# A change to a kernel

A Trainium2 kernel in Tile. Each change is traced through the code before it is run; then its result is given, and at the end why.

## The inputs

From the reference program:

~~~python
D_MODEL = 1024
BATCH = 1
SEQ = 1024
DEPTH = 1
HGRN_EXPAND = 128
HGRN_WIDTH = D_MODEL
HGRN_HEADS = HGRN_WIDTH // HGRN_EXPAND
HGRN_HEAD_V = HGRN_WIDTH // HGRN_HEADS
HGRN_CHUNK = 16
POOL_WINDOWS = (2, 4, 8, 16)
POOL_GROUPS = len(POOL_WINDOWS)
POOL_WIDTH = D_MODEL
POOL_GROUP_DIM = POOL_WIDTH // POOL_GROUPS
D_FF = 4 * D_MODEL
IN_COLS = 4 * HGRN_WIDTH + POOL_WIDTH + 2 * D_MODEL
DEEPNORM_ALPHA = (2.0 * DEPTH) ** 0.25
DEEPNORM_BETA = (8.0 * DEPTH) ** -0.25
LN_EPS = 1e-5
RMS_EPS = 1e-6
kernel_name = "hgrn2_multiscale_pool_gated_hybrid_deepnorm"
_drawn_inputs = setup_inputs
def setup_inputs(seed: int = 0) -> dict:
    key = jax.random.key(seed)
    ks = jax.random.split(key, 15)
    f32 = jnp.float32
    nrm = lambda k, s: jax.random.normal(k, s, f32)
    return {
        "x": nrm(ks[0], (BATCH, SEQ, D_MODEL)),
        "w_in": nrm(ks[1], (DEPTH, D_MODEL, IN_COLS)) * D_MODEL ** -0.5,
        "lb_logits": nrm(ks[2], (DEPTH + 1, HGRN_WIDTH)) * 0.5,
        "hgrn_norm_g": 1.0 + 0.05 * nrm(ks[3], (DEPTH, HGRN_WIDTH)),
        "w_a": nrm(ks[4], (DEPTH, HGRN_WIDTH, D_MODEL)) * HGRN_WIDTH ** -0.5,
        "w_pool": nrm(ks[5], (DEPTH, POOL_GROUPS, POOL_GROUP_DIM, POOL_GROUP_DIM)) * POOL_GROUP_DIM ** -0.5,
        "pool_scale": 1.0 + 0.05 * nrm(ks[6], (DEPTH, POOL_WIDTH)),
        "w_out": nrm(ks[7], (DEPTH, D_MODEL, D_MODEL)) * (D_MODEL ** -0.5) * DEEPNORM_BETA,
        "ln1_g": 1.0 + 0.05 * nrm(ks[8], (DEPTH, D_MODEL)),
        "ln1_b": 0.02 * nrm(ks[9], (DEPTH, D_MODEL)),
        "w_up": nrm(ks[10], (DEPTH, D_MODEL, D_FF)) * D_MODEL ** -0.5,
        "w_down": nrm(ks[11], (DEPTH, D_FF, D_MODEL)) * (D_FF ** -0.5) * DEEPNORM_BETA,
        "ln2_g": 1.0 + 0.05 * nrm(ks[12], (DEPTH, D_MODEL)),
        "ln2_b": 0.02 * nrm(ks[13], (DEPTH, D_MODEL)),
    }
def setup_inputs(seed=0):
    import zlib
    import numpy as np
    out = dict(_drawn_inputs(seed))
    spreads = {}
    factors = {'lb_logits': 6.24, 'hgrn_norm_g': 8.0, 'pool_scale': 4.593, 'ln1_b': 2.727, 'ln2_b': 2.755}
    for name, (base, spread) in spreads.items():
        noise = np.random.default_rng([zlib.crc32(name.encode()), seed]).standard_normal(out[name].shape)
        drawn = base * np.exp(spread * noise) if base else spread * noise
        out[name] = __import__('jax').numpy.asarray(drawn.astype(out[name].dtype))
    for name, factor in factors.items():
        out[name] = (out[name] * factor).astype(out[name].dtype)
    return out
~~~

## The kernel

This version passes the check below.

~~~python
import math
from contextlib import ExitStack, nullcontext
import concourse.bass as bass
import concourse.tile as tile
from concourse import mybir
from concourse.masks import make_identity
from concourse._compat import with_exitstack
F32 = mybir.dt.float32
F32R = mybir.dt.float32r
U32 = mybir.dt.uint32
AF = mybir.ActivationFunctionType
ALU = mybir.AluOpType
_TC = dict(schedule_with_timeline_sim=True)
P = 128
S = 1024
D = 1024
FF = 4096
KT = D // P
HEADS = 8
HALF = 512
CH = HALF // P
SUB = 16
NB = HALF // SUB
HALO = 16
WINDOWS = (2, 4, 8, 16)
ALPHA = 2.0 ** 0.25
LN_EPS = 1e-5
RMS_EPS = 1e-6
QSCALE = float(P) ** -0.5
PSUM = bass.MemoryType.PSUM
@with_exitstack
def tile_hybrid_block(
    ctx: ExitStack,
    tc: tile.TileContext,
    x: bass.AP,
    w_in: bass.AP,
    lb_logits: bass.AP,
    hgrn_norm_g: bass.AP,
    w_a: bass.AP,
    w_pool: bass.AP,
    pool_scale: bass.AP,
    w_out: bass.AP,
    ln1_g: bass.AP,
    ln1_b: bass.AP,
    w_up: bass.AP,
    w_down: bass.AP,
    ln2_g: bass.AP,
    ln2_b: bass.AP,
    out: bass.AP,
):
    nc = tc.nc
    V, A, G, PE = nc.vector, nc.scalar, nc.gpsimd, nc.tensor
    x2, out2 = x[0], out[0]
    w_in, w_a, w_out, w_up, w_down, w_pool = (
        t[0] for t in (w_in, w_a, w_out, w_up, w_down, w_pool)
    )
    const = ctx.enter_context(tc.tile_pool(name="const", bufs=1))
    act = ctx.enter_context(tc.tile_pool(name="act", bufs=42))
    wp = ctx.enter_context(tc.tile_pool(name="wp", bufs=3))
    rows = ctx.enter_context(tc.tile_pool(name="rows", bufs=8))
    pp = ctx.enter_context(tc.tile_pool(name="pp", bufs=4, space=PSUM))
    seq = [0]
    def nm(s):
        seq[0] += 1
        return f"{s}_{seq[0]}"
    def act_tile():
        return act.tile([P, HALF], F32R, tag="act", name=nm("act"))
    def ps_tile(tag="pj", bufs=4):
        return pp.tile([P, HALF], F32, tag=tag, name=nm("ps_" + tag), bufs=bufs)
    def f(t):
        return t.bitcast(F32)
    def load_weight(src, shape, pool=None, tag="", bufs=3, urgent=True):
        n = shape[0] * shape[1]
        pool = pool or wp
        with tc.high_priority() if urgent else nullcontext():
            raw = wp.tile([P, 1024], F32, tag="raw", name=nm("raw"), bufs=2)
            hi = pool.tile([P, 1024], F32R, tag=tag + "wh", name=nm("wh"), bufs=bufs)
            lo = pool.tile([P, 1024], F32R, tag=tag + "wl", name=nm("wl"), bufs=bufs)
            nc.sync.dma_start(out=raw[:, :n].rearrange("p (a b) -> p a b", b=shape[1]), in_=src)
            A.copy(hi[:, :n], raw[:, :n])
            V.tensor_sub(lo[:, :n], raw[:, :n], f(hi[:, :n]))
        return tuple(t[:, :n].rearrange("p (a b) -> p a b", b=shape[1]) for t in (hi, lo))
    def load_cols(src, c0, kt=KT, ncols=P, **kw):
        return load_weight(src[:, c0 : c0 + ncols].rearrange("(k p) c -> p k c", p=P), (kt, ncols), **kw)
    def load_rows(src, r0, **kw):
        return load_weight(src[r0 : r0 + P, :].rearrange("p (k c) -> p k c", c=HALF), (2, HALF), **kw)
    def mm3(ps, terms):
        n = len(terms)
        for i, (wh, wl, xh, xl) in enumerate(terms):
            PE.matmul(ps, wh, xh, start=i == 0, stop=False)
            PE.matmul(ps, wh, xl, start=False, stop=False)
            PE.matmul(ps, wl, xh, start=False, stop=i == n - 1)
    def split_act(src):
        hi, lo = act_tile(), act_tile()
        A.copy(hi, src)
        V.tensor_sub(lo, src, f(hi))
        return hi, lo
    ident = const.tile([P, P], F32, name="ident")
    make_identity(nc, ident)
    cmask = const.tile([P, P], F32, name="cmask")
    G.memset(cmask, 1.0)
    G.affine_select(
        out=cmask, in_=cmask, compare_op=ALU.is_ge, fill=0.0, base=0,
        pattern=[[1, P]], channel_multiplier=-1,
    )
    starts = const.tile([P, NB, SUB], F32, name="starts")
    G.memset(starts, 0.0)
    G.memset(starts[:, :, 0:1], 1.0)
    eps_rms = const.tile([P, 1], F32, name="eps_rms")
    G.memset(eps_rms, RMS_EPS)
    eps_ln = const.tile([P, 1], F32, name="eps_ln")
    G.memset(eps_ln, LN_EPS)
    inv_n = const.tile([P, HALO], F32, name="inv_n")
    for i in range(HALO):
        G.memset(inv_n[:, i : i + 1], 1.0 / (i + 1))
    att = [const.tile([P, CH, P], F32, name=f"att{i}") for i in range(2)]
    for t in att:
        G.memset(t, 0.0)
    xh = [[None] * KT for _ in range(2)]
    xl = [[None] * KT for _ in range(2)]
    def split_x(u, rt, th, tl, step=CH, banks=False):
        for k in range(KT):
            th[u][k], tl[u][k] = act_tile(), act_tile()
        for c0 in range(0, CH, step):
            w = slice(c0 * P, (c0 + step) * P)
            for k in range(KT):
                ps = ps_tile("hg" if k % 2 and banks else "tr", 2)
                for c in range(c0, c0 + step):
                    PE.transpose(ps[:, c * P : (c + 1) * P], rt[c][:, k * P : (k + 1) * P], ident)
                A.copy(th[u][k][:, w], ps[:, w])
                V.tensor_sub(tl[u][k][:, w], ps[:, w], f(th[u][k][:, w]))
    rt = []
    for t in range(8):
        rt.append(rows.tile([P, D], F32, tag="rows", name=nm("xr")))
        nc.sync.dma_start(out=rt[t], in_=x2[t * P : (t + 1) * P, :])
        if t == 0:
            early = {D: load_cols(w_in, D, urgent=False)}
    split_x(0, rt[:CH], xh, xl, 2, True)
    early[0] = load_cols(w_in, 0, urgent=False)
    split_x(1, rt[CH:], xh, xl, CH, True)
    prm_r = const.tile([32, P], F32, name="prm_r")
    nc.sync.dma_start(out=prm_r[0:16, :], in_=lb_logits.rearrange("l (j p) -> (l j) p", p=P))
    nc.sync.dma_start(out=prm_r[16:24, :], in_=hgrn_norm_g[0].rearrange("(j p) -> j p", p=P))
    nc.sync.dma_start(out=prm_r[24:32, :], in_=pool_scale[0].rearrange("(j p) -> j p", p=P))
    prm = const.tile([P, 32], F32, name="prm")
    ps = ps_tile("tr", 2)
    PE.transpose(ps[:, 0:32], prm_r, ident[0:32, 0:32])
    V.tensor_copy(prm, ps[:, 0:32])
    g_col, pscale = prm[:, 16:24], prm[:, 24:32]
    lb = const.tile([P, 8], F32, name="lb")
    one_lb = const.tile([P, 8], F32, name="one_lb")
    e01 = const.tile([P, 16], F32, name="e01")
    V.tensor_max(lb, prm[:, 0:8], prm[:, 8:16])
    V.tensor_sub(e01[:, 0:8], prm[:, 0:8], lb)
    V.tensor_sub(e01[:, 8:16], prm[:, 8:16], lb)
    A.activation(e01, e01, AF.Exp)
    V.tensor_add(lb, e01[:, 0:8], e01[:, 8:16])
    V.reciprocal(lb, lb)
    V.tensor_mul(lb, lb, e01[:, 0:8])
    V.tensor_scalar(one_lb, lb, -1.0, 1.0, ALU.mult, ALU.add)
    with tc.tile_pool(name="tmp", bufs=1) as tmp:
        def tt(tag, bufs=1):
            return tmp.tile([P, HALF], F32, tag=tag, name=nm(tag), bufs=bufs)
        def tw(tag, bufs=1):
            return tmp.tile([P, HALO + HALF], F32, tag=tag, name=nm(tag), bufs=bufs)
        def small(tag, shape, bufs=2):
            return tmp.tile(shape, F32, tag=tag, name=nm(tag), bufs=bufs)
        def project(c0, evac):
            wh, wl = early[c0] if c0 in early else load_cols(w_in, c0)
            for u in range(2):
                ps = ps_tile()
                n = HALF // 2 if c0 == D and u == 0 else HALF
                for w in (slice(i, i + n) for i in range(0, HALF, n)):
                    mm3(ps[:, w], [(wh[:, k], wl[:, k], xh[u][k][:, w], xl[u][k][:, w]) for k in range(KT)])
                with tc.high_priority():
                    evac(u, ps)
        def head_inputs(h):
            fs, qs, og = [], [], []
            def ev_f(u, ps):
                t = tw("sig", 4)[:, :HALF]
                A.activation(t, ps, AF.Sigmoid)
                V.tensor_scalar(t, t, one_lb[:, h : h + 1], lb[:, h : h + 1], ALU.mult, ALU.add)
                fs.append(t)
            def ev_q(u, ps):
                t = tt("q", 3)
                A.activation(t, ps, AF.Sigmoid)
                V.scalar_tensor_tensor(t, ps, QSCALE, t, ALU.mult, ALU.mult)
                qs.append(t)
            def ev_og(u, ps):
                t = tt("og", 3)
                A.activation(t, ps, AF.Sigmoid)
                og.append(t)
            project(1 * D + h * P, ev_f)
            project(0 * D + h * P, ev_q)
            project(3 * D + h * P, ev_og)
            return fs, qs, og
        def pair_values(h):
            ws = [
                load_weight(
                    w_in[k4 * P : (k4 + 4) * P, 2 * D + h * P : 2 * D + (h + 2) * P].rearrange("(k p) c -> p k c", p=P),
                    (4, 2 * P),
                )
                for k4 in (0, 4)
            ]
            vs = []
            for u in range(2):
                v = tmp.tile([P, CH, 2, P], F32, tag="v", name=nm("v"), bufs=3)
                vs.append(v)
                for c2 in range(0, CH, 2):
                    ps = ps_tile()
                    for c in range(2):
                        w = slice((c2 + c) * P, (c2 + c + 1) * P)
                        mm3(ps[:, c * 2 * P : (c + 1) * 2 * P], [
                            (xh[u][k][:, w], xl[u][k][:, w], *(wt[:, k % 4] for wt in ws[k // 4])) for k in range(KT)
                        ])
                    with tc.high_priority():
                        A.copy(v[:, c2 : c2 + 2].rearrange("p c h d -> p (c h d)"), ps)
            return vs
        def blk(t):
            return t.rearrange("p (b s) -> p b s", s=SUB)
        def pair(t):
            return t.rearrange("p (b e s) -> p b e s", e=2, s=SUB)
        def half64(t, e):
            return t.rearrange("p (c e b s) -> p c e b s", e=2, b=2, s=2 * SUB)[:, :, e]
        def bc(a, shape):
            return a.unsqueeze(len(a.shape)).to_broadcast(shape)
        def hgrn(h, u, ft, q, v, og, state):
            fd = tt("tA")
            V.tensor_tensor_scan(fd, starts.rearrange("p b s -> p (b s)"), ft, 1.0, ALU.max, ALU.mult)
            V.tensor_scalar(ft, ft, -1.0, 1.0, ALU.mult, ALU.add)
            k = ft
            r = tt("tC")
            V.reciprocal(r, fd)
            T = small("T", [P, NB])
            G.tensor_copy(T, blk(fd)[:, :, SUB - 1])
            T2 = T.rearrange("p (b e) -> p b e", e=2)
            p32 = small("p32", [P, CH, 4])
            p32f = p32.rearrange("p c b -> p (c b)")
            G.tensor_mul(p32f, T2[:, :, 0], T2[:, :, 1])
            p64 = small("p64", [P, CH, 2])
            p32p = p32f.rearrange("p (b e) -> p b e", e=2)
            G.tensor_mul(p64.rearrange("p c e -> p (c e)"), p32p[:, :, 0], p32p[:, :, 1])
            dec = small("dec", [P, CH])
            G.tensor_mul(dec, p64[:, :, 0], p64[:, :, 1])
            eq = small("eq", [P, CH, 4])
            G.memset(eq[:, :, 0:1], 1.0)
            G.tensor_copy(eq[:, :, 1], p32[:, :, 0])
            G.tensor_copy(eq[:, :, 2], p64[:, :, 0])
            G.tensor_mul(eq[:, :, 3], p64[:, :, 0], p32[:, :, 2])
            ek = small("ek", [P, CH, 4])
            G.memset(ek[:, :, 3:4], 1.0)
            G.tensor_copy(ek[:, :, 2], p32[:, :, 3])
            G.tensor_copy(ek[:, :, 1], p64[:, :, 1])
            G.tensor_mul(ek[:, :, 0], p64[:, :, 1], p32[:, :, 1])
            V.tensor_mul(q, q, fd)
            kc = tt("tD")
            V.tensor_mul(kc, k, r)
            kr = tt("tE")
            V.tensor_mul(blk(kr), blk(kc), bc(T, [P, NB, SUB]))
            V.tensor_copy(pair(kc)[:, :, 0], pair(kr)[:, :, 0])
            qc = tt("tF")
            V.tensor_copy(pair(qc)[:, :, 1], pair(q)[:, :, 1])
            V.tensor_mul(
                pair(qc)[:, :, 0], pair(q)[:, :, 0],
                bc(pair(r)[:, :, 0, SUB - 1], [P, NB // 2, SUB]),
            )
            V.tensor_mul(pair(q)[:, :, 1], pair(q)[:, :, 1], bc(T2[:, :, 0], [P, NB // 2, SUB]))
            V.tensor_mul(pair(kr)[:, :, 0], pair(kr)[:, :, 0], bc(T2[:, :, 1], [P, NB // 2, SUB]))
            q64 = tmp.tile([P, CH, 2, 32], F32, tag="q64", name=nm("q64"))
            k64 = tmp.tile([P, CH, 2, 32], F32, tag="k64", name=nm("k64"))
            V.tensor_copy(q64[:, :, 0], half64(q, 1)[:, :, 0])
            V.tensor_mul(q64[:, :, 1], half64(q, 1)[:, :, 1], bc(p32[:, :, 2], [P, CH, 32]))
            V.tensor_copy(k64[:, :, 1], half64(kr, 0)[:, :, 1])
            V.tensor_mul(k64[:, :, 0], half64(kr, 0)[:, :, 0], bc(p32[:, :, 1], [P, CH, 32]))
            qi = tt("tA")
            b32 = lambda t: t.rearrange("p (b s) -> p b s", s=32)
            V.tensor_mul(b32(qi), b32(q), bc(eq.rearrange("p c b -> p (c b)"), [P, 16, 32]))
            ke = tt("tC")
            V.tensor_mul(b32(ke), b32(kr), bc(ek.rearrange("p c b -> p (c b)"), [P, 16, 32]))
            pt = ps_tile("tr", 2)
            for c in range(CH):
                PE.transpose(pt[:, c * P : (c + 1) * P], ke[:, c * P : (c + 1) * P], ident)
            ket = tt("tH")
            A.copy(ket, pt)
            ds = ps_tile("hg", 2)
            for c in range(CH):
                PE.matmul(ds[:, c * P : (c + 1) * P], ket[:, c * P : (c + 1) * P], v[:, c, h % 2], start=True, stop=True)
            st = tt("st", 2)
            for c in range(CH):
                o = st[:, c * P : (c + 1) * P]
                if state is None and c == 0:
                    V.tensor_copy(o, ds[:, 0:P])
                else:
                    prev = state[:, 3 * P :] if c == 0 else st[:, (c - 1) * P : c * P]
                    V.scalar_tensor_tensor(o, prev, dec[:, c : c + 1], ds[:, c * P : (c + 1) * P], ALU.mult, ALU.add)
            sc = ps_tile("hg", 2)
            for c in range(CH):
                w = slice(c * P, (c + 1) * P)
                PE.matmul(sc[:, w], kc[:, w], qc[:, w], start=True, stop=True)
            for c in range(CH):
                PE.matmul(
                    sc[0:64, c * P + 64 : (c + 1) * P],
                    k64[:, c].rearrange("p a b -> p (a b)"),
                    q64[:, c].rearrange("p a b -> p (a b)"),
                    start=True, stop=True,
                )
            for c in range(CH):
                for b in (0, 2):
                    lo = c * P + b * 32
                    PE.matmul(
                        sc[b * 32 : b * 32 + 32, lo + 32 : lo + 64],
                        kr[:, lo : lo + 32], q[:, lo + 32 : lo + 64], start=True, stop=True,
                    )
            at = att[(2 * h + u) % 2]
            V.copy_predicated(
                at, cmask.bitcast(U32).unsqueeze(1).to_broadcast([P, CH, P]),
                sc.rearrange("p (c t) -> p c t", t=P),
            )
            o = ps_tile("hg", 2)
            for c in range(CH):
                w = slice(c * P, (c + 1) * P)
                first = state is None and c == 0
                PE.matmul(o[:, w], at[:, c], v[:, c, h % 2], start=True, stop=first)
                if not first:
                    prev = state[:, 3 * P :] if c == 0 else st[:, (c - 1) * P : c * P]
                    PE.matmul(o[:, w], qi[:, w], prev, start=False, stop=True)
            ss = small("ss", [P, CH])
            on = tt("tH")
            for c in range(CH):
                w = slice(c * P, (c + 1) * P)
                A.activation(on[:, w], o[:, w], AF.Square, accum_out=ss[:, c : c + 1])
            A.activation(ss, ss, AF.Sqrt, bias=eps_rms, scale=1.0 / P)
            V.reciprocal(ss, ss)
            for c in range(CH):
                w = slice(c * P, (c + 1) * P)
                A.activation(on[:, w], o[:, w], AF.Copy, scale=ss[:, c : c + 1])
            pt = ps_tile("tr", 2)
            for c in range(CH):
                PE.transpose(pt[:, c * P : (c + 1) * P], on[:, c * P : (c + 1) * P], ident)
            V.scalar_tensor_tensor(og, pt, g_col[:, h : h + 1], og, ALU.mult, ALU.mult)
            return st, split_act(og)
        m = [None] * 8
        def apply_w_a(hp, parts):
            ws = [load_rows(w_a, (hp + i) * P) for i in range(2)]
            for j in range(8):
                if m[j] is None:
                    m[j] = rows.tile([P, S], F32, tag="rows", name=nm("m"))
            for u in range(2):
                for j in range(8):
                    ps = ps_tile()
                    mm3(ps, [
                        (*(w[:, j // CH, j % CH * P : (j % CH + 1) * P] for w in ws[i]), *parts[hp + i][u])
                        for i in range(2)
                    ])
                    mu = m[j][:, u * HALF : (u + 1) * HALF]
                    if hp == 0:
                        A.copy(mu, ps)
                    else:
                        V.tensor_add(mu, mu, ps)
        nxt = head_inputs(0)
        vs_nxt = pair_values(0)
        parts = {}
        for h in range(HEADS):
            fs, qs, og = nxt
            if h % 2 == 0:
                vs = vs_nxt
            state, parts[h] = None, []
            for u in range(2):
                state, hl = hgrn(h, u, fs[u], qs[u], vs[u], og[u], state)
                parts[h].append(hl)
            if h + 1 < HEADS:
                nxt = head_inputs(h + 1)
                if h % 2:
                    vs_nxt = pair_values(h + 1)
            if h >= 2 and h % 2 == 0:
                apply_w_a(h - 2, parts)
        def pool_inputs(g):
            pv = [[None, None], [None, None]]
            for i in range(2):
                def ev_pv(u, ps):
                    t = tw("sig", 4)
                    if u == 0:
                        G.memset(t[:, 0:HALO], 0.0)
                    else:
                        G.tensor_copy(t[:, 0:HALO], pv[i][0][:, HALF:])
                    A.copy(t[:, HALO:], ps)
                    pv[i][u] = t
                project(4 * D + (2 * g + i) * P, ev_pv)
            return pv
        pv = pool_inputs(0)
        apply_w_a(6, parts)
        merged = [[None] * KT for _ in range(2)]
        for g, win in enumerate(WINDOWS):
            if g:
                pv = pool_inputs(g)
            pl = [[None, None], [None, None]]
            for u in range(2):
                for i in range(2):
                    cur = pv[i][u]
                    for lev in range(g + 1):
                        s = 1 << lev
                        nx = tw("tA" if lev % 2 == 0 else "tC")
                        lo = 2 * s - 1
                        V.tensor_add(nx[:, lo:], cur[:, lo:], cur[:, lo - s : HALO + HALF - s])
                        cur = nx
                    pd = tt("tD")
                    V.scalar_tensor_tensor(pd, cur[:, HALO:], 1.0 / win, pv[i][u][:, HALO:], ALU.mult, ALU.subtract)
                    if u == 0:
                        V.tensor_mul(pd[:, : win - 1], cur[:, HALO : HALO + win - 1], inv_n[:, : win - 1])
                        V.tensor_sub(pd[:, : win - 1], pd[:, : win - 1], pv[i][u][:, HALO : HALO + win - 1])
                    hl = tmp.tile([P, 2, HALF], F32R, tag="v", name=nm("pl"), bufs=3)
                    hi, lo = hl[:, 0], hl[:, 1]
                    A.copy(hi, pd)
                    V.tensor_sub(lo, pd, f(hi))
                    pl[u][i] = (hi, lo)
            wph, wpl = load_cols(w_pool[g], 0, kt=2, ncols=256)
            for i in range(2):
                j = 2 * g + i
                gb = [None, None]
                def ev_gb(u, ps):
                    gb[u] = tt("og", 3)
                    A.activation(gb[u], ps, AF.Sigmoid)
                def ev_ga(u, ps):
                    t = tt("tE")
                    A.activation(t, ps, AF.Sigmoid)
                    mu = m[j][:, u * HALF : (u + 1) * HALF]
                    V.tensor_mul(mu, mu, t)
                project(6 * D + j * P, ev_gb)
                project(5 * D + j * P, ev_ga)
                for u in range(2):
                    ps = ps_tile()
                    mm3(ps, [
                        (wph[:, c, i * P : (i + 1) * P], wpl[:, c, i * P : (i + 1) * P], *pl[u][c])
                        for c in range(2)
                    ])
                    V.scalar_tensor_tensor(gb[u], ps, pscale[:, j : j + 1], gb[u], ALU.mult, ALU.mult)
                    mu = m[j][:, u * HALF : (u + 1) * HALF]
                    V.tensor_add(mu, mu, gb[u])
                    merged[u][j] = split_act(mu)
    with tc.tile_pool(name="mlp", bufs=1) as mp:
        lng = {}
        for name, src in (("g1", ln1_g), ("b1", ln1_b), ("g2", ln2_g), ("b2", ln2_b)):
            lng[name] = mp.tile([P, D], F32, tag="ln_" + name[0], name="ln_" + name)
            nc.scalar.dma_start(out=lng[name], in_=src.to_broadcast([P, D]))
        def stats(t, cc, st):
            V.bn_stats(st[:, cc], t[:, cc * HALF : (cc + 1) * HALF])
        def layer_norm(t, st, gk, bk, fast=False):
            mv = mp.tile([P, 4], F32, tag="lmv", name=nm("lmv"), bufs=4)
            mean, rstd = mv[:, 0:1], mv[:, 2:3]
            V.bn_aggr(mv[:, 0:2], st)
            A.activation(rstd, mv[:, 1:2], AF.Sqrt, bias=eps_ln)
            halves = [slice(i * HALF, (i + 1) * HALF) for i in range(2)]
            if fast:
                for w in halves:
                    V.scalar_tensor_tensor(t[:, w], t[:, w], mean, lng[gk][:, w], ALU.subtract, ALU.mult)
                V.reciprocal(rstd, rstd)
                for w in halves:
                    V.scalar_tensor_tensor(t[:, w], t[:, w], rstd, lng[bk][:, w], ALU.mult, ALU.add)
                return
            V.reciprocal(rstd, rstd)
            V.tensor_scalar(mv[:, 3:4], mean, rstd, -1.0, ALU.mult, ALU.mult)
            A.activation(t, t, AF.Identity, bias=mv[:, 3:4], scale=rstd)
            V.tensor_mul(t, t, lng[gk])
            G.tensor_add(t, t, lng[bk])
        def stat_tile():
            return mp.tile([P, 2, 6], F32, tag="lst", name=nm("lst"), bufs=8)
        moving = dict(pool=mp, tag="m", bufs=4)
        r = [None] * 8
        st1 = [None] * 8
        x1h = [[None] * KT for _ in range(2)]
        x1l = [[None] * KT for _ in range(2)]
        for cc in range(2):
            wo = []
            for k2 in range(0, KT, 2):
                hi, lo = load_weight(
                    w_out[k2 * P : (k2 + 2) * P, cc * HALF : (cc + 1) * HALF].rearrange("(k p) c -> p k c", p=P),
                    (2, HALF), **({} if cc == 0 and k2 < 6 else moving),
                )
                for k in range(2):
                    wo.append((hi[:, k], lo[:, k]))
            for t in range(8):
                u, c = divmod(t, CH)
                if cc == 0:
                    r[t] = rows.tile([P, D], F32, tag="rows", name=nm("r"))
                    st1[t] = stat_tile()
                    nc.sync.dma_start(out=r[t], in_=x2[t * P : (t + 1) * P, :])
                ps = ps_tile()
                w = slice(c * P, (c + 1) * P)
                mm3(ps, [(merged[u][k][0][:, w], merged[u][k][1][:, w], *wo[k]) for k in range(KT)])
                rc = r[t][:, cc * HALF : (cc + 1) * HALF]
                V.scalar_tensor_tensor(rc, rc, ALPHA, ps, ALU.mult, ALU.add)
                stats(r[t], cc, st1[t])
                if cc == 1:
                    layer_norm(r[t], st1[t], "g1", "b1", c >= CH - 2)
                    if c == CH - 1:
                        split_x(u, r[u * CH : t + 1], x1h, x1l)
        def up(ws, u):
            hs = []
            for wh, wl in ws:
                ps = ps_tile()
                mm3(ps, [(wh[:, k], wl[:, k], x1h[u][k], x1l[u][k]) for k in range(KT)])
                with tc.high_priority():
                    rl = mp.tile([P, HALF], F32, tag="rl", name=nm("rl"), bufs=3)
                    A.activation(rl, ps, AF.Relu)
                    V.tensor_mul(rl, rl, rl)
                    hs.append(split_act(rl))
            return hs
        def down(hs, wd, u, first, last):
            for c in range(CH):
                t = u * CH + c
                w = slice(c * P, (c + 1) * P)
                st = stat_tile() if last else None
                for cc in range(2):
                    ps = ps_tile("hg" if cc else "pj", 2 if cc else 4)
                    mm3(ps, [
                        (hh[:, w], hl[:, w], wh[:, cc], wl[:, cc])
                        for (hh, hl), (wh, wl) in zip(hs, wd)
                    ])
                    y = r[t][:, cc * HALF : (cc + 1) * HALF]
                    if first:
                        V.scalar_tensor_tensor(y, y, ALPHA, ps, ALU.mult, ALU.add)
                    else:
                        V.tensor_add(y, y, ps)
                    if last:
                        stats(r[t], cc, st)
                if last:
                    layer_norm(r[t], st, "g2", "b2", t == 7)
                    for i, q in enumerate((nc.sync, nc.scalar) if t == 7 else (nc.sync,)):
                        w = slice(i * HALF, (i + 1) * HALF if t == 7 else D)
                        q.dma_start(out=out2[t * P : (t + 1) * P, w], in_=r[t][:, w])
        NF = 2
        blocks = [range(i, i + NF) for i in range(0, FF // P, NF)]
        for fb in blocks[:-2]:
            ws = [load_cols(w_up, i * P) for i in fb]
            hs = [up(ws, u) for u in range(2)]
            wd = [load_rows(w_down, i * P, **moving) for i in fb]
            for u in range(2):
                down(hs[u], wd, u, fb[0] == 0, False)
        ws = [load_cols(w_up, i * P) for i in blocks[-2]]
        hs = [up(ws, u) for u in range(2)]
        ws = [load_cols(w_up, i * P) for i in blocks[-1]]
        wd = [
            load_rows(w_down, i * P, **moving)
            for b in blocks[-2:] for i in b
        ]
        for u in range(2):
            hs[u] += up(ws, u)
            down(hs[u], wd, u, False, True)
_INS = [
    "x", "w_in", "lb_logits", "hgrn_norm_g", "w_a", "w_pool", "pool_scale", "w_out",
    "ln1_g", "ln1_b", "w_up", "w_down", "ln2_g", "ln2_b",
]
_OUTS = [((1, 1024, 1024), "float32")]
def kernel(**inputs):
    import numpy as _np
    import concourse.bacc as _bacc
    import concourse.tile as _tile
    from concourse import mybir as _mybir
    from concourse.bass_utils import run_bass_kernel_spmd as _run
    nc = _bacc.Bacc("TRN2", target_bir_lowering=False, num_devices=1)
    arrays, args = {}, []
    for name in _INS:
        a = _np.ascontiguousarray(inputs[name])
        arrays[f"in_{name}_dram"] = a
        args.append(nc.dram_tensor(f"in_{name}_dram", a.shape, _mybir.dt.from_np(a.dtype), kind="ExternalInput").ap())
    for i, (shape, dtype) in enumerate(_OUTS):
        dt = _mybir.dt.from_np(_np.dtype(dtype))
        args.append(nc.dram_tensor(f"out_{i}_dram", shape, dt, kind="ExternalOutput").ap())
    with _tile.TileContext(nc, **_TC) as tc:
        tile_hybrid_block(tc, *args)
    r = _run(nc, [arrays], core_ids=[0])
    got = tuple(r.results[0][f"out_{i}_dram"] for i in range(len(_OUTS)))
    return got[0]
~~~

## The check

Each version is built for the chip and then run in the instruction-level simulator with its race detector on. The run must end, and the outputs must be finite and agree with the reference within bounds. A version can fail by a data race, a semaphore race, a deadlock, NaN or inf, wrong values, a read of memory that it has not written, or a refusal by the build. The simulator fills memory that was never written with NaN and refuses most reads of bytes that still belong to an earlier tile. Tile gives a tile its slot at its first write; tiles of one tag take their slots in the order in which the code first writes them, while other ready work may be reordered; a deadlock over slots is found when the kernel is built.

## Change 1, to the kernel above

~~~diff
--- before.py
+++ after.py
@@ -55,10 +55,14 @@
         t[0] for t in (w_in, w_a, w_out, w_up, w_down, w_pool)
     )
     const = ctx.enter_context(tc.tile_pool(name="const", bufs=1))
-    act = ctx.enter_context(tc.tile_pool(name="act", bufs=42))
-    wp = ctx.enter_context(tc.tile_pool(name="wp", bufs=3))
     rows = ctx.enter_context(tc.tile_pool(name="rows", bufs=8))
     pp = ctx.enter_context(tc.tile_pool(name="pp", bufs=4, space=PSUM))
+    hd = ctx.enter_context(tc.tile_pool(name="hd", bufs=1, space=bass.MemoryType.DRAM))
+    stat = ctx.enter_context(tc.tile_pool(name="stat", bufs=1))
+    act_scope = ExitStack()
+    act = act_scope.enter_context(tc.tile_pool(name="act", bufs=42))
+    w_scope = ExitStack()
+    wp = w_scope.enter_context(tc.tile_pool(name="wp", bufs=3, side="right"))
     seq = [0]
     def nm(s):
         seq[0] += 1
@@ -103,9 +107,6 @@
         out=cmask, in_=cmask, compare_op=ALU.is_ge, fill=0.0, base=0,
         pattern=[[1, P]], channel_multiplier=-1,
     )
-    starts = const.tile([P, NB, SUB], F32, name="starts")
-    G.memset(starts, 0.0)
-    G.memset(starts[:, :, 0:1], 1.0)
     eps_rms = const.tile([P, 1], F32, name="eps_rms")
     G.memset(eps_rms, RMS_EPS)
     eps_ln = const.tile([P, 1], F32, name="eps_ln")
@@ -113,9 +114,6 @@
     inv_n = const.tile([P, HALO], F32, name="inv_n")
     for i in range(HALO):
         G.memset(inv_n[:, i : i + 1], 1.0 / (i + 1))
-    att = [const.tile([P, CH, P], F32, name=f"att{i}") for i in range(2)]
-    for t in att:
-        G.memset(t, 0.0)
     xh = [[None] * KT for _ in range(2)]
     xl = [[None] * KT for _ in range(2)]
     def split_x(u, rt, th, tl, step=CH, banks=False):
@@ -158,7 +156,13 @@
     V.reciprocal(lb, lb)
     V.tensor_mul(lb, lb, e01[:, 0:8])
     V.tensor_scalar(one_lb, lb, -1.0, 1.0, ALU.mult, ALU.add)
-    with tc.tile_pool(name="tmp", bufs=1) as tmp:
+    with tc.tile_pool(name="tmp", bufs=1, side="right") as tmp:
+        starts = tmp.tile([P, NB, SUB], F32, name="starts")
+        G.memset(starts, 0.0)
+        G.memset(starts[:, :, 0:1], 1.0)
+        att = [tmp.tile([P, CH, P], F32, name=f"att{i}") for i in range(2)]
+        for t in att:
+            G.memset(t, 0.0)
         def tt(tag, bufs=1):
             return tmp.tile([P, HALF], F32, tag=tag, name=nm(tag), bufs=bufs)
         def tw(tag, bufs=1):
@@ -437,38 +441,60 @@
                     mu = m[j][:, u * HALF : (u + 1) * HALF]
                     V.tensor_add(mu, mu, gb[u])
                     merged[u][j] = split_act(mu)
-    with tc.tile_pool(name="mlp", bufs=1) as mp:
-        lng = {}
-        for name, src in (("g1", ln1_g), ("b1", ln1_b), ("g2", ln2_g), ("b2", ln2_b)):
-            lng[name] = mp.tile([P, D], F32, tag="ln_" + name[0], name="ln_" + name)
-            nc.scalar.dma_start(out=lng[name], in_=src.to_broadcast([P, D]))
-        def stats(t, cc, st):
-            V.bn_stats(st[:, cc], t[:, cc * HALF : (cc + 1) * HALF])
-        def layer_norm(t, st, gk, bk, fast=False):
-            mv = mp.tile([P, 4], F32, tag="lmv", name=nm("lmv"), bufs=4)
-            mean, rstd = mv[:, 0:1], mv[:, 2:3]
-            V.bn_aggr(mv[:, 0:2], st)
-            A.activation(rstd, mv[:, 1:2], AF.Sqrt, bias=eps_ln)
-            halves = [slice(i * HALF, (i + 1) * HALF) for i in range(2)]
-            if fast:
-                for w in halves:
-                    V.scalar_tensor_tensor(t[:, w], t[:, w], mean, lng[gk][:, w], ALU.subtract, ALU.mult)
-                V.reciprocal(rstd, rstd)
-                for w in halves:
-                    V.scalar_tensor_tensor(t[:, w], t[:, w], rstd, lng[bk][:, w], ALU.mult, ALU.add)
-                return
+    def stats(t, cc, st):
+        V.bn_stats(st[:, cc], t[:, cc * HALF : (cc + 1) * HALF])
+    def layer_norm(t, st, gamma, beta, fast=False):
+        mv = stat.tile([P, 4], F32, tag="lmv", name=nm("lmv"), bufs=4)
+        mean, rstd = mv[:, 0:1], mv[:, 2:3]
+        V.bn_aggr(mv[:, 0:2], st)
+        A.activation(rstd, mv[:, 1:2], AF.Sqrt, bias=eps_ln)
+        halves = [slice(i * HALF, (i + 1) * HALF) for i in range(2)]
+        if fast:
+            for w in halves:
+                V.scalar_tensor_tensor(t[:, w], t[:, w], mean, gamma[:, w], ALU.subtract, ALU.mult)
             V.reciprocal(rstd, rstd)
-            V.tensor_scalar(mv[:, 3:4], mean, rstd, -1.0, ALU.mult, ALU.mult)
-            A.activation(t, t, AF.Identity, bias=mv[:, 3:4], scale=rstd)
-            V.tensor_mul(t, t, lng[gk])
-            G.tensor_add(t, t, lng[bk])
-        def stat_tile():
-            return mp.tile([P, 2, 6], F32, tag="lst", name=nm("lst"), bufs=8)
+            for w in halves:
+                V.scalar_tensor_tensor(t[:, w], t[:, w], rstd, beta[:, w], ALU.mult, ALU.add)
+            return
+        V.reciprocal(rstd, rstd)
+        V.tensor_scalar(mv[:, 3:4], mean, rstd, -1.0, ALU.mult, ALU.mult)
+        A.activation(t, t, AF.Identity, bias=mv[:, 3:4], scale=rstd)
+        V.tensor_mul(t, t, gamma)
+        G.tensor_add(t, t, beta)
+    def stat_tile():
+        return stat.tile([P, 2, 6], F32, tag="lst", name=nm("lst"), bufs=8)
+    def ln_params(pool, **srcs):
+        out = []
+        for name, src in srcs.items():
+            out.append(pool.tile([P, D], F32, tag="ln_" + name, name="ln_" + name))
+            nc.scalar.dma_start(out=out[-1], in_=src.to_broadcast([P, D]))
+        return out
+    NP = FF // P // 2
+    hid = [[hd.tile([P, HALF], F32, tag=f"h{i}_{s}", name=f"h{i}_{s}") for s in range(7)] for i in range(NP)]
+    r = [None] * 8
+    xc = {name: [None] * CH for name in ("a11", "a12", "a22", "s1", "s2", "s3", "s4")}
+    xf = {name: [None] * CH for name in ("a11", "a12")}
+    def split(src, tile_of):
+        hi, lo = tile_of(), tile_of()
+        A.copy(hi, src)
+        V.tensor_sub(lo, src, f(hi))
+        return hi, lo
+    def transposed(u, k):
+        ps = ps_tile("tr", 2)
+        for c in range(CH):
+            PE.transpose(ps[:, c * P : (c + 1) * P], r[u * CH + c][:, k * P : (k + 1) * P], ident)
+        return ps
+    def first_tokens():
+        for k in range(KT):
+            name, kp = ("a11", "a12")[k // CH], k % CH
+            ps = transposed(0, k)
+            xc[name][kp] = split(ps, act_tile)
+            xf[name][kp] = f(act_tile())
+            A.copy(xf[name][kp], ps)
+    with tc.tile_pool(name="wo", bufs=1, side="right", reuse_waits="tile") as mp:
+        g1, b1 = ln_params(mp, g1=ln1_g, b1=ln1_b)
         moving = dict(pool=mp, tag="m", bufs=4)
-        r = [None] * 8
         st1 = [None] * 8
-        x1h = [[None] * KT for _ in range(2)]
-        x1l = [[None] * KT for _ in range(2)]
         for cc in range(2):
             wo = []
             for k2 in range(0, KT, 2):
@@ -491,61 +517,185 @@
                 V.scalar_tensor_tensor(rc, rc, ALPHA, ps, ALU.mult, ALU.add)
                 stats(r[t], cc, st1[t])
                 if cc == 1:
-                    layer_norm(r[t], st1[t], "g1", "b1", c >= CH - 2)
-                    if c == CH - 1:
-                        split_x(u, r[u * CH : t + 1], x1h, x1l)
-        def up(ws, u):
-            hs = []
-            for wh, wl in ws:
-                ps = ps_tile()
-                mm3(ps, [(wh[:, k], wl[:, k], x1h[u][k], x1l[u][k]) for k in range(KT)])
-                with tc.high_priority():
-                    rl = mp.tile([P, HALF], F32, tag="rl", name=nm("rl"), bufs=3)
-                    A.activation(rl, ps, AF.Relu)
-                    V.tensor_mul(rl, rl, rl)
-                    hs.append(split_act(rl))
-            return hs
-        def down(hs, wd, u, first, last):
-            for c in range(CH):
-                t = u * CH + c
-                w = slice(c * P, (c + 1) * P)
-                st = stat_tile() if last else None
-                for cc in range(2):
-                    ps = ps_tile("hg" if cc else "pj", 2 if cc else 4)
-                    mm3(ps, [
-                        (hh[:, w], hl[:, w], wh[:, cc], wl[:, cc])
-                        for (hh, hl), (wh, wl) in zip(hs, wd)
-                    ])
-                    y = r[t][:, cc * HALF : (cc + 1) * HALF]
-                    if first:
-                        V.scalar_tensor_tensor(y, y, ALPHA, ps, ALU.mult, ALU.add)
-                    else:
-                        V.tensor_add(y, y, ps)
-                    if last:
-                        stats(r[t], cc, st)
-                if last:
-                    layer_norm(r[t], st, "g2", "b2", t == 7)
-                    for i, q in enumerate((nc.sync, nc.scalar) if t == 7 else (nc.sync,)):
-                        w = slice(i * HALF, (i + 1) * HALF if t == 7 else D)
-                        q.dma_start(out=out2[t * P : (t + 1) * P, w], in_=r[t][:, w])
-        NF = 2
-        blocks = [range(i, i + NF) for i in range(0, FF // P, NF)]
-        for fb in blocks[:-2]:
-            ws = [load_cols(w_up, i * P) for i in fb]
-            hs = [up(ws, u) for u in range(2)]
-            wd = [load_rows(w_down, i * P, **moving) for i in fb]
-            for u in range(2):
-                down(hs[u], wd, u, fb[0] == 0, False)
-        ws = [load_cols(w_up, i * P) for i in blocks[-2]]
-        hs = [up(ws, u) for u in range(2)]
-        ws = [load_cols(w_up, i * P) for i in blocks[-1]]
-        wd = [
-            load_rows(w_down, i * P, **moving)
-            for b in blocks[-2:] for i in b
-        ]
-        for u in range(2):
-            hs[u] += up(ws, u)
-            down(hs[u], wd, u, False, True)
+                    layer_norm(r[t], st1[t], g1, b1, c >= CH - 2)
+                    if t == CH - 1:
+                        first_tokens()
+    w_scope.close()
+    with tc.tile_pool(name="up", bufs=1, side="right", reuse_waits="tile") as up:
+        def c_tile():
+            return up.tile([P, HALF], F32, tag="c", name=nm("c"), bufs=8)
+        n_x = [0]
+        def x_tile():
+            n_x[0] += 1
+            return act_tile() if n_x[0] > 15 else up.tile([P, HALF], F32R, tag="x", name=nm("x"), bufs=15)
+        def second_tokens():
+            s1 = []
+            for kp in range(CH):
+                ps = transposed(1, kp)
+                a21 = c_tile()
+                A.copy(a21, ps)
+                ps = transposed(1, kp + CH)
+                xc["a22"][kp] = split(ps, x_tile)
+                s1.append(f(act_tile()))
+                V.tensor_add(s1[kp], a21, ps)
+                V.tensor_sub(a21, xf["a11"][kp], a21)
+                xc["s3"][kp] = split(a21, x_tile)
+                s2 = xf["a11"][kp]
+                V.tensor_sub(s2, s1[kp], s2)
+                xc["s2"][kp] = split(s2, act_tile)
+                V.tensor_sub(xf["a12"][kp], xf["a12"][kp], s2)
+            for kp in range(CH):
+                xc["s1"][kp] = split(s1[kp], act_tile)
+            for kp in range(CH):
+                xc["s4"][kp] = split(xf["a12"][kp], act_tile)
+        def w_raw(i):
+            raw = []
+            for kh in range(2):
+                t = up.tile([P, CH, 2, P], F32, tag="raw", name=nm("raw"), bufs=2)
+                nc.sync.dma_start(
+                    out=t.rearrange("p k n c -> p k (n c)"),
+                    in_=w_up[kh * HALF : (kh + 1) * HALF, i * 2 * P : (i + 1) * 2 * P].rearrange("(k p) c -> p k c", p=P),
+                )
+                raw += [t[:, :, 0], t[:, :, 1]]
+            return raw
+        def w_part(src):
+            return split(src, lambda: up.tile([P, CH, P], F32R, tag="w", name=nm("w"), bufs=14))
+        def w_diff(a, b):
+            t = up.tile([P, CH, P], F32, tag="t", name=nm("t"), bufs=3)
+            V.tensor_sub(t, a, b)
+            return t
+        def prod(ps, w, name, first):
+            wh, wl = w
+            for k, (th, tl) in enumerate(xc[name]):
+                PE.matmul(ps, wh[:, k], th, start=first and k == 0, stop=False, skip_group_check=True)
+                PE.matmul(ps, wh[:, k], tl, start=False, stop=False, skip_group_check=True)
+                PE.matmul(ps, wl[:, k], th, start=False, stop=k == CH - 1, skip_group_check=True)
+        def copied(ps):
+            t = c_tile()
+            A.copy(t, ps)
+            return t
+        def added(a, ps):
+            V.tensor_add(a, a, ps)
+            return a
+        def relu2(t, src):
+            A.activation(t, src, AF.Relu)
+            A.activation(t, t, AF.Square)
+            return t
+        for i in range(NP):
+            b11, b12, b21, b22 = w_raw(i)
+            pa, pc, pz = ps_tile(), ps_tile(), ps_tile("hg", 2)
+            prod(pa, w_part(b11), "a11", True)
+            c11 = copied(pa)
+            prod(pc, w_part(b21), "a12", True)
+            if i == 0:
+                second_tokens()
+            t1 = w_diff(b12, b11)
+            t2 = w_diff(b22, t1)
+            prod(pa, w_part(t2), "s2", False)
+            h11 = relu2(added(c11, pc), c11)
+            c21 = copied(pa)
+            prod(pz, w_part(w_diff(b22, b12)), "s3", True)
+            c22 = copied(pz)
+            prod(pa, w_part(t1), "s1", False)
+            V.tensor_sub(t2, b21, t2)
+            prod(pz, w_part(t2), "a22", False)
+            h22 = relu2(added(c22, pa), c22)
+            prod(pa, w_part(b22), "s4", False)
+            h21 = relu2(added(c21, pz), c21)
+            h12 = relu2(c_tile(), pa)
+            def put(slot, t):
+                nc.sync.dma_start(out=hid[i][slot], in_=t)
+            s1 = c_tile()
+            V.tensor_add(s1, h21, h22)
+            put(4, s1)
+            put(3, h22)
+            V.tensor_sub(h21, h11, h21)
+            put(5, h21)
+            put(0, h11)
+            s2 = c_tile()
+            V.tensor_sub(s2, s1, h11)
+            put(2, s2)
+            s4 = c_tile()
+            V.tensor_sub(s4, h12, s2)
+            put(1, h12)
+            put(6, s4)
+    act_scope.close()
+    M = 4
+    with tc.tile_pool(name="dn", bufs=1, reuse_waits="tile") as dn:
+        g2, b2 = ln_params(dn, g2=ln2_g, b2=ln2_b)
+        def d_tile(tag, bufs, dt=F32):
+            return dn.tile([P, 2, HALF], dt, tag=tag, name=nm(tag), bufs=bufs)
+        def d_split(src, tag):
+            return split(src, lambda: d_tile(tag, 8, F32R))
+        def d_diff(a, b):
+            t = d_tile("dt", 6)
+            V.tensor_sub(t, a, b)
+            return t
+        touched = set()
+        def add_to(t, n, ps):
+            y = r[t][:, n * HALF : (n + 1) * HALF]
+            if (t, n) not in touched:
+                V.scalar_tensor_tensor(y, y, ALPHA, ps, ALU.mult, ALU.add)
+                touched.add((t, n))
+            else:
+                V.tensor_add(y, y, ps)
+        steps = (
+            ("p1", 0, 1, True, (0, 0)), ("p2", 1, 0, True, (0, 0)), ("p6", 2, 1, False, (1, 0)),
+            ("p7", 5, 0, True, (1, 1)), ("p5", 4, 1, False, (1, 1)), ("p4", 3, 0, False, (1, 0)),
+            ("p3", 6, 1, False, (0, 1)),
+        )
+        NBLK = NP // M
+        for b in range(NBLK):
+            banks = [
+                [ps_tile() for _ in range(CH)],
+                [ps_tile(tag, 2) for tag in ("hg", "hg", "tr", "tr")],
+            ]
+            if b % 2:
+                banks.reverse()
+            ws = []
+            for g in range(2):
+                raw = dn.tile([P, 4, D], F32, tag="draw", name=nm("draw"), bufs=3)
+                r0 = (b * M + g * 2) * 2 * P
+                nc.sync.dma_start(out=raw, in_=w_down[r0 : r0 + 4 * P, :].rearrange("(k p) c -> p k c", p=P))
+                v = raw.rearrange("p (g s) (n c) -> p g s n c", s=2, n=2)
+                ws.append([v[:, :, s, n] for s in range(2) for n in range(2)])
+            t1, t2 = [None] * 2, [None] * 2
+            for name, slot, chain, fresh, (u, nh) in steps:
+                ops = []
+                for g in range(2):
+                    hf = d_tile("hf", 3)
+                    for p in range(2):
+                        nc.sync.dma_start(out=hf[:, p], in_=hid[b * M + g * 2 + p][slot])
+                    hp = d_split(hf, "dh")
+                    b11, b12, b21, b22 = ws[g]
+                    if name == "p6":
+                        t1[g] = d_diff(b12, b11)
+                        t2[g] = d_diff(b22, t1[g])
+                    elif name == "p4":
+                        V.tensor_sub(t2[g], b21, t2[g])
+                    src = dict(p1=b11, p2=b21, p6=t2[g], p5=t1[g], p4=t2[g], p3=b22).get(name)
+                    if name == "p7":
+                        src = d_diff(b22, b12)
+                    ops.append((*hp, *d_split(src, "dw")))
+                last = b == NBLK - 1
+                for c in range(CH):
+                    ps = banks[1 - chain][c]
+                    w = slice(c * P, (c + 1) * P)
+                    for n in range(M):
+                        hh, hl, wh, wl = (t[:, n % 2] for t in ops[n // 2])
+                        PE.matmul(ps, hh[:, w], wh, start=fresh and n == 0, stop=False, skip_group_check=True)
+                        PE.matmul(ps, hh[:, w], wl, start=False, stop=False, skip_group_check=True)
+                        PE.matmul(ps, hl[:, w], wh, start=False, stop=n == M - 1, skip_group_check=True)
+                    t = u * CH + c
+                    add_to(t, nh, ps)
+                    if last and name in ("p4", "p3"):
+                        st = stat_tile()
+                        for cc in range(2):
+                            stats(r[t], cc, st)
+                        layer_norm(r[t], st, g2, b2, t == CH - 1)
+                        for q, eng in enumerate((nc.sync, nc.scalar) if t == CH - 1 else (nc.sync,)):
+                            w = slice(q * HALF, (q + 1) * HALF if t == CH - 1 else D)
+                            eng.dma_start(out=out2[t * P : (t + 1) * P, w], in_=r[t][:, w])
 _INS = [
     "x", "w_in", "lb_logits", "hgrn_norm_g", "w_a", "w_pool", "pool_scale", "w_out",
     "ln1_g", "ln1_b", "w_up", "w_down", "ln2_g", "ln2_b",
~~~

### Trace

**Step 1. Hunks in order.**
- Pools: `act` and `wp` move into `act_scope` and `w_scope`, with `wp` on the right side. New pools are `hd` (DRAM) and `stat`.
- `starts` and `att` move from `const` to `tmp`, and `tmp` goes to the right side.
- Pool `mlp` is replaced by `wo` (right), `up` (right) and `dn` (left). `stats`, `layer_norm` and `stat_tile` move out and use `stat`.
- `hid` is 16 x 7 DRAM tiles. `xc` and `xf` hold activation operands.
- The up projection becomes a seven-product 2x2 scheme on PSUM tiles `pa`, `pc`, `pz`.
- The down projection becomes seven `steps` over four blocks on all 8 banks (pj 4, hg 2, tr 2).

**Step 2. Space while `tmp` is open.**
Bytes per partition, with 32-byte padding:
- act 42·2048 = 86016, wp 32768, rows 32768, together 151552.
- const: ident, cmask and prm_r 1536; two eps 64; inv_n 64; prm 128; lb and one_lb 64; e01 64; total 1920.
- stat: lmv 4·32 = 128, lst 8·64 = 512, total 640.
- tmp: sig 8448, q 6144, og 6144, v 12288, tA and tC 4224, tD/tE/tF/tH 8192, small tags 832, q64 and k64 2048, st 4096, starts 2048, att 4096, total 58560.

The sum is 212672. The Trainium skill's SBUF page gives 224 less 16 KiB, so 208 KiB = 212992. It fits with at most 320 bytes left. Small builder reserves are not printed, so this margin keeps some risk.

**Step 3. Space in the later pools.**
- `up`: c 16384, x 30720, raw 8192, w 28672, t 6144, total 90112. With act 86016, rows 32768 and 2560 for const and stat it comes to 211456, under the limit by about 1,400.
- `dn`: draw 48 KiB, hf 12, dt 24, dh 32, dw 32, ln 8, total 156 KiB. With rows and the small pools it is about 190.5 KiB.
- `wo` needs 40 KiB beside wp 32, act 84 and rows 32, far under.

Right-side closing order is tmp, wo, wp (`w_scope.close()`), then up. On the left, act is topmost when `act_scope.close()` runs. Both are nested properly.

**Step 4. Can `act` slots run out?**
All of `merged` holds 32. At cc=1, t=3, `first_tokens` wants 8·3 = 24. `merged[0]`'s 16 tiles have their last reader at t=3, so 10+16 = 26 are free, and occupancy becomes 40.

`second_tokens` comes after `merged[1]`'s last read, starting from 24. `x_tile` is called 16 times: 15 go to `x`, and the last (s3 lo, kp=3) goes to act. Each kp adds one s1 and two s2, then frees `xf["a11"][kp]`:
- kp=0 leaves 26, kp=1 leaves 28, kp=2 leaves 30.
- kp=3 rises to 34 and leaves 33.
- The s1 splits go 35/34, 36/35, 37/36, 38/37.
- The s4 splits go 39/38, 40/39, 41/40, 42/41.

The peak is 42 of 42. Every freed tile's last reader is the split just traced, so no wait points forward. The residents a11, a12, s2, s1, s4 and the extra one are 41, and no more act tiles follow.

**Step 5. Other tags in `up`.**
w: seven `w_part` calls of 2 make 14 of 14. t: t1, t2 and the s3 difference make 3 of 3. raw: 2 of 2, released by `w_part(b22)`. c: i=0 writes c11, four a21, c21, c22, h12 (8), then s1, s2, s4, which take slots of finished a21 and early tiles. For later i, 7 per trip drain through DMA reads. No cycle forms.

**Step 6. Is the up algebra right?**
Operands: S1=a21+a22, S3=a11−a21, S2=S1−a11, S4=a12−S2. The in-place order reads a21 for s1 before overwriting it, and subtracts `s2` from `xf["a12"]` after forming it. Weights: `w_raw` returns b11, b12 from kh=0 and b21, b22 from kh=1. t1=b12−b11, t2=b22−t1.
- `pa`=P1, copied to c11; with `pc`=P2, c11 becomes C11.
- `pa`+=S2·T2 gives U2, copied to c21.
- `pz`=S3·(b22−b12)=P7, copied to c22; `pa`+=S1·t1 gives U4; c22 = P7+U4 = C22.
- t2 becomes b21−t2, so `pz` = P7−P4, and c21 = U2+P7−P4 = C21.
- `pa`+=S4·b22 gives C12.

Every output holds.

**Step 7. PSUM continuation after `stop`.**
`pa` is read, then extended by matmuls with start=False. The PSUM page says last_mm changes nothing and that a synchronised read in the middle of a group is allowed. The only clear is start=True at k=0 of a fresh product, in a tile that owns its whole bank. Each later write covers the same full 512 columns, so it accumulates. Tile orders these same-bank accesses by tracked dependencies.

**Step 8. DRAM slots.**
Slots: 0 h11, 1 h12, 2 s2, 3 h22, 4 s1, 5 h11−h21, 6 h12−s2. The step table reads p1:0, p2:1, p6:2, p7:5, p5:4, p4:3, p3:6, matching. `h21` is overwritten after s1 reads it, and DMA'd only afterwards. All seven slots of each i in 0..15 are written. Blocks read `b*M+g*2+p`: 0..3 at b=0, 8..11 at b=2, 12..15 at b=3. They are pool tiles, so write-before-read is tracked rather than left to queue order.

**Step 9. Down indices and algebra.**
`r0=(b*M+g*2)*256`; row group k=2p+s matches i's halves. At b=3, g=1, r0=3584 and the end is 4096. Chain 1 holds P1, U2, U4, C12; chain 0 holds P2, then fresh P7, then P7−P4. Adds:
- (0,0) gets P1+P2.
- (1,0) gets U2+(P7−P4).
- (1,1) gets P7+U4.
- (0,1) gets U4+P3.

All are right. `touched` applies ALPHA once per (t,n). Final norms at p4 (t=4..7) find (1,1) finished at p5; those at p3 (t=0..3) find (0,0) finished. t=3 comes last.

**Step 10. Down slots and banks.**
`banks.reverse()` for odd b makes b=1's p1 use hg/tr, last used by b=0's p4, and p2 use pj, freed by p3. dt: t1, t2 for two g and two p7 differences make 6 of 6; the next block's t1 waits for p5's split, which is earlier work. draw 3: the next block's second load waits for p3's split of b22. dh and dw use 4 of 8 per step.

**Step 11. Operand legality.**
`V.tensor_add(s1[kp], a21, ps)`, `added` and `add_to` each take one PSUM input. Matmul operands of the up and down products come from F32R tiles written by `split`. GpSimd touches only SBUF. DMAs move SBUF and DRAM. `starts` and `att` are memset in `tmp` before `hgrn`. The implementations of `side` and `reuse_waits="tile"` are not printed; no fault follows from that.

**Step 12. Weighing.**
No certain fault was found. The riskiest new access is the reuse of act slots in `second_tokens` at 42 of 42, closed by `xc["s2"][kp] = split(s2, act_tile)`, which ends `xf["a11"][kp]`'s life, and the matching s1 and s4 splits. Remaining risk lies in the small space margin and the cross-pool reuse waits. The forecast is that the version should pass.

Verdict before the run: it passes the check (chance of passing: 80 in 100).

### Result

The version passed the check. It also gave the right result on a Trainium2 chip.

## Why change 1 passed

A near version deadlocked:

~~~text
DeadlockException: Deadlock detected!
Tile draw_1805_10889 (needed by I-10890, InstDMACopy from kernel.py::659) is waiting for a slot of tag 'draw' of pool 'dn' (bufs=3); all of that tag's slots are held by draw_1718_10343, draw_1719_10345, draw_1804_10887.
Tile dt_1757_10584 (needed by I-10585, InstTensorTensor from kernel.py::632) is waiting for a slot of tag 'dt' of pool 'dn' (bufs=4); all of that tag's slots are held by dt_1743_10502, dt_1744_10504, dt_1750_10517, dt_1751_10519.
[cut]
~~~

From that version to this one:

~~~diff
--- before.py
+++ after.py
@@ -629,5 +629,5 @@
             return split(src, lambda: d_tile(tag, 8, F32R))
         def d_diff(a, b):
-            t = d_tile("dt", 4)
+            t = d_tile("dt", 6)
             V.tensor_sub(t, a, b)
             return t
~~~

The count that separates the two versions is tag `dt` in pool `dn`. In each block the `p6` step calls `d_diff` four times, filling `t1[0]`, `t2[0]`, `t1[1]` and `t2[1]`. By the order of `steps`, `p7` comes next and makes `d_diff(b22, b12)` once per `g`. The `t1` tiles are last read in `p5` and the `t2` tiles in `p4`, both after `p7`. So four tiles stay held while the two p7 differences are made one after the other. The first is read by its own `d_split` before the second is made, so the peak in code order is five. `t = d_tile("dt", 6)` covers it with one slot to spare. In the next block, the p7 differences have already been released by their `d_split`, and the later p5 and p4 reads release the rest.

With four slots, the message shows a `dt` tile needed by an InstTensorTensor while four others hold every slot. The id pairs fit `t1` and `t2` of the two groups. After 1751 the code names two `dw` tiles, one `hf` and two `dh`, so 1757 is the first `p7` difference. Its slot depends on reads that come after it. The `draw` wait is likely a consequence: the next block's second load needs the slot of a weight tile that `p7` and later steps still read. `draw` has three slots in both versions, and only `dt` differs.

The rule comes from the code's order and the message: a tile cannot wait for a slot whose holders are read only by work that must come after that tile, by its data or by the order in which a tag's tiles take their slots.

The trace in hindsight. Step 10 decided it: "t1, t2 for two g and two p7 differences make 6 of 6". That counts the tiles made; at most five must be held at once, since the first p7 difference is split before the second is made.

- Step 10 also says "the next block's t1 waits for p5's split". The p7 differences are released earlier, by p7's own splits.
- Step 4, "Every freed tile's last reader is the split just traced", and step 12, which has `split(s2, act_tile)` end that life, are false for `xf["a11"][kp]`. Its last reader is the following `V.tensor_sub(xf["a12"][kp], xf["a12"][kp], s2)`. The peak of 42 stands.
- Step 5, "released by `w_part(b22)`", holds only for the kh=1 tile. The kh=0 tile ends at `w_diff(b22, b12)`.

The result settles the space margin and the unseen `side` and `reuse_waits` code for this build.

To carry over. When a change adds a tag whose tiles are kept across later steps, walk the steps in code order and count the tiles still to be read when each new one is first written. The slot count must reach that peak, unless the holders' reads can be reordered ahead of the new tile.
